# A change to a kernel

A Trainium2 kernel in Tile. Each change is traced through the code before it is run; then its result is given, and at the end why.

## The inputs

From the reference program:

~~~python
D_MODEL = 1024
BATCH = 1
SEQ = 256
DEPTH = 2
CTX_LEN = 256
GRID_W = 64
EPS = 1e-6
CONV_W = D_MODEL // 4
CONV_K = 31
MLSTM_DH = 64
MLSTM_W = D_MODEL // 4
MLSTM_HEADS = MLSTM_W // MLSTM_DH
MLSTM_CHUNK = 64
DIFF_DH = 64
DIFF_DV = 2 * DIFF_DH
DIFF_W = D_MODEL // 2
DIFF_HEADS = DIFF_W // DIFF_DV
MIX_W = CONV_W + MLSTM_W + DIFF_W
Q_BLOCK = 128
ROPE_BASE = 10000.0
AXIS_ROT = DIFF_DH // 2
IN_SIZES = (2 * CONV_W, MLSTM_W, MLSTM_W, MLSTM_W, MLSTM_W, 4 * MLSTM_HEADS, 2 * DIFF_HEADS * DIFF_DH, 2 * DIFF_HEADS * DIFF_DH, DIFF_W)
IN_W = sum(IN_SIZES)
PEER_HEADS = 8
PEER_DK = 128
N_KEYS = 128
N_EXPERTS = N_KEYS * N_KEYS
PEER_TOPK = 16
TOKEN_BLOCK = 128
kernel_name = "hybrid_conv_mlstm_diffattn_peer_block"
_drawn_inputs = setup_inputs
def setup_inputs(seed: int = 0) -> dict:
    key = jax.random.key(seed)
    ks = jax.random.split(key, 24)
    f32 = jnp.float32
    def nrm(k, shape, scale):
        return jax.random.normal(k, shape, f32) * scale
    gate_offset = jnp.array([0.0, 3.0, 0.0, 3.0], f32)[None, :, None]
    return {
        "x": nrm(ks[0], (BATCH, SEQ, D_MODEL), 1.0),
        "c": nrm(ks[1], (BATCH, D_MODEL), 1.0),
        "ctx": nrm(ks[2], (BATCH, CTX_LEN, D_MODEL), 1.0),
        "c_ctx": nrm(ks[3], (D_MODEL,), 1.0),
        "ada_w": nrm(ks[4], (DEPTH, D_MODEL, 6 * D_MODEL), 0.5 * D_MODEL ** -0.5),
        "ada_b": nrm(ks[5], (DEPTH, 6 * D_MODEL), 0.02),
        "norm1_g": 1.0 + nrm(ks[6], (DEPTH, D_MODEL), 0.02),
        "norm2_g": 1.0 + nrm(ks[7], (DEPTH, D_MODEL), 0.02),
        "w_in": nrm(ks[8], (DEPTH, D_MODEL, IN_W), D_MODEL ** -0.5),
        "conv_w": nrm(ks[9], (DEPTH, CONV_K, 1, CONV_W), CONV_K ** -0.5),
        "conv_b": nrm(ks[10], (DEPTH, CONV_W), 0.02),
        "conv_ln_g": 1.0 + nrm(ks[11], (DEPTH, CONV_W), 0.02),
        "conv_ln_b": nrm(ks[12], (DEPTH, CONV_W), 0.02),
        "mlstm_gate_b": gate_offset + nrm(ks[13], (DEPTH, 4, MLSTM_HEADS), 0.5),
        "mlstm_norm_g": 1.0 + nrm(ks[14], (DEPTH, MLSTM_DH), 0.02),
        "diff_lambda": nrm(ks[15], (DEPTH, 4, DIFF_DH), 0.1),
        "diff_norm_g": 1.0 + nrm(ks[16], (DEPTH, DIFF_DV), 0.02),
        "w_out": nrm(ks[17], (DEPTH, MIX_W, D_MODEL), MIX_W ** -0.5),
        "peer_wq": nrm(ks[18], (DEPTH, D_MODEL, PEER_HEADS * PEER_DK), D_MODEL ** -0.5),
        "peer_keys": nrm(ks[19], (DEPTH, PEER_HEADS, 2, N_KEYS, PEER_DK // 2), (PEER_DK // 2) ** -0.5),
        "peer_u": nrm(ks[20], (DEPTH, N_EXPERTS, D_MODEL), D_MODEL ** -0.5),
        "peer_v": nrm(ks[21], (DEPTH, N_EXPERTS, D_MODEL), PEER_HEADS ** -0.5),
        "final_g": 1.0 + nrm(ks[22], (D_MODEL,), 0.02),
    }
def setup_inputs(seed=0):
    import zlib
    import numpy as np
    out = dict(_drawn_inputs(seed))
    spreads = {}
    factors = {'norm1_g': 5.138,
     'norm2_g': 4.378,
     'conv_b': 7.519,
     'conv_ln_g': 8.0,
     'conv_ln_b': 8.0,
     'mlstm_norm_g': 8.0,
     'diff_lambda': 8.0,
     'diff_norm_g': 7.298,
     'final_g': 2.828}
    for name, (base, spread) in spreads.items():
        noise = np.random.default_rng([zlib.crc32(name.encode()), seed]).standard_normal(out[name].shape)
        drawn = base * np.exp(spread * noise) if base else spread * noise
        out[name] = jnp.asarray(drawn.astype(out[name].dtype))
    for name, factor in factors.items():
        out[name] = (out[name] * factor).astype(out[name].dtype)
    return out
~~~

## The kernel

This version passes the check below. Parts that the changes do not touch are left out, as marked.

~~~python
import math
from contextlib import ExitStack
import concourse.bass as bass
import concourse.tile as tile
from concourse import mybir
F32 = mybir.dt.float32
F32R = mybir.dt.float32r
BF = mybir.dt.bfloat16
I32 = mybir.dt.int32
U32 = mybir.dt.uint32
AF = mybir.ActivationFunctionType
OP = mybir.AluOpType
AX = mybir.AxisListType
D = 1024
T = 256
NB = 8
DEPTH = 2
EPS = 1e-6
CONV_K = 31
NEG = -3.0e38
SPLIT = 3072.0
TG = 32
TT = 512
NPRE = (128, 104)
RATE = (((1, 3), (5, 8)), ((1, 2), (9, 8)))
UB = (5, 8)
UR = (2, 4)
VB = (5, 6)
VR = (2, 3)
AB = (6, 4)
SPREAD = (('ap', 'as', 'ap', 'ds'), ('as', 'ds'))
LAG = (16, 4)
HB = 4
LO = ('p', 'p')
ORDER = ('kmcvkk0k123', 'kmcvkk0k123')
NSUM = 4
MORE = (4, 6)
WB = 5
BUFS = ({"r256": 7, "p256": 3, "c512": 1, "o512": 2, "l512": 4, "s512": 2, "y512": 2, "d512": 4, "t256": 2, "z8": 8},
        {"r256": 12, "p256": 4, "c256": 2, "o256": 2, "l256": 8, "s256": 4, "y256": 4, "d512": 6, "t256": 2, "z8": 12})
SMALLS = (("ada_b", (48,)), ("norm1_g", (NB,)), ("norm2_g", (NB,)), ("conv_w", (2, CONV_K)), ("conv_b", (2,)),
          ("conv_ln_g", (2,)), ("conv_ln_b", (2,)), ("gate_b", (1,)), ("mlstm_norm_g", (1,)), ("diff_norm_g", (1,)))
SMALL = sum(math.prod(k) for _, k in SMALLS)
BLK_A, BLK_MQ, BLK_MK, BLK_MO, BLK_MG, BLK_DQ, BLK_DK = 0, 4, 6, 8, 10, 11, 15
class Net:
    def __init__(self, ctx, tc, I, out):
        self.tc, self.nc, self.I, self.out = tc, tc.nc, I, out
        self.const = ctx.enter_context(tc.tile_pool(name="const", bufs=1))
        self.act = ctx.enter_context(tc.tile_pool(name="act", bufs=1))
        self.wts = ctx.enter_context(tc.tile_pool(name="wts", bufs=2))
        self.dram = ctx.enter_context(tc.tile_pool(name="dram", bufs=1, space=bass.MemoryType.DRAM))
    def ps(self, tag="f"):
        return self.psum.tile([128, 512], F32, name=tag, tag=tag, bufs=self.pbufs[tag])
    def w(self, cols, name, dt=F32, parts=128, fam="r"):
        size = next(k for k in (8, 256, 512, 1024) if k >= cols)
        tag = f"{fam}{size}"
        return self.work.tile([parts, cols], dt, name=name, tag=tag, bufs=self.bufs.get(tag, 1))
    def setup(self):
        nc, C, I = self.nc, self.const, self.I
        self.x = C.tile([128, NB, TT], F32, name="x")
        self.cc = C.tile([128, NB, 2], F32, name="cc")
        nc.sync.dma_start(self.cc, I["cc"])
        for k in range(0, NB, 2):
            nc.gpsimd.dma_start(self.x[:, k:k + 2], I["x"][:, k:k + 2])
        sg = C.tile([128, NB, 2], F32, name="ccs")
        nc.scalar.activation(sg, self.cc, AF.Sigmoid)
        nc.vector.tensor_mul(self.cc, self.cc, sg)
        ji = self.act.tile([128, 128], I32, name="ji", tag="hl")
        nc.gpsimd.iota(ji, pattern=[[1, 128]], base=0, channel_multiplier=-1)
        self.ident = C.tile([128, 128], F32, name="ident")
        nc.vector.tensor_scalar(self.ident, ji, 0.0, None, op0=OP.is_equal)
        self.iota = C.tile([128, 128], F32, name="iota")
        nc.gpsimd.iota(self.iota, pattern=[[1, 128]], base=0, channel_multiplier=0,
                       allow_small_or_imprecise_dtypes=True)
        self.rank = C.tile([128, 17], BF, name="rank")
        nc.vector.tensor_copy(self.rank, self.iota[:, :17])
        self.ones = C.tile([128, 128], F32, name="ones")
        nc.vector.memset(self.ones, 1.0)
        self.blk = C.tile([128, 128], F32, name="blk")
        nc.vector.memset(self.blk, 0.0)
        for s in range(2):
            nc.vector.memset(self.blk[64 * s:64 * s + 64, 64 * s:64 * s + 64], 1.0)
        self.rsx = C.tile([128, TT], F32, name="rsx")
        self.eps = C.tile([128, 1], F32, name="eps")
        nc.vector.memset(self.eps, EPS)
        self.zero = C.tile([64, 1], F32, name="zero")
        nc.vector.memset(self.zero, 0.0)
        self.perm = C.tile([128, 128], F32, name="perm")
        nc.gpsimd.dma_start(self.perm, I["c_perm"])
        self.rope = C.tile([128, 2, T], F32, name="rope")
        nc.gpsimd.dma_start(self.rope, I["c_rope"])
        self.sel = C.tile([128, 64], F32R, name="sel")
        nc.vector.tensor_add(self.sel, self.ident[:, :64], self.ident[:, 64:])
        self.selp = C.tile([128, 4, 128], F32R, name="selp")
        for d in range(2):
            for b in range(2):
                for s in range(2):
                    r = 32 * d + 2 * b + s
                    nc.vector.tensor_copy(self.selp[:, 2 * d + b, 64 * s:64 * s + 64],
                                          self.sel[:, r:r + 1].to_broadcast([128, 64]))
        self.fg = C.tile([128, NB], F32, name="fg")
        nc.gpsimd.dma_start(self.fg, I["final_g"])
    def layer_small(self, l):
        nc, I = self.nc, self.I
        P = {}
        small = self.const.tile([128, SMALL], F32, name=f"small{l}")
        nc.sync.dma_start(small, I["small"][l])
        k = 0
        for name, shape in SMALLS:
            n = int(math.prod(shape))
            P[name] = small[:, k:k + n]
            if len(shape) == 2:
                P[name] = P[name].rearrange("p (a b) -> p a b", a=shape[0])
            k += n
        lp = self.wts.tile([128, D], F32, name="wt", tag="wt", bufs=2)[:, :256].rearrange("p (a b) -> p a b", a=4)
        src = I["diff_lambda"]
        nc.sync.dma_start(lp, bass.AP(tensor=src.tensor, offset=src.offset + l * 256,
                                        ap=[[0, 128], [64, 4], [1, 64]]))
        nc.vector.tensor_mul(lp[:, 0::2, :], lp[:, 0::2, :], lp[:, 1::2, :])
        dt = self.const.tile([128, 2], F32, name=f"lpd{l}")
        nc.vector.tensor_reduce(dt, lp[:, 0::2, :], axis=AX.X, op=OP.add)
        self.lam_exp = nc.scalar.activation(dt, dt, AF.Exp)
        P["lam"] = self.const.tile([128, 1], F32, name=f"lam{l}")
        li = 0.8 - 0.6 * math.exp(-0.3 * l)
        nc.vector.scalar_tensor_tensor(P["lam"], dt[:, 0:1], float(li), dt[:, 1:2], op0=OP.add, op1=OP.subtract)
        nc.vector.tensor_scalar(P["diff_norm_g"], P["diff_norm_g"], float(1.0 - li), None, op0=OP.mult)
        P["mod"] = self.const.tile([128, 48, 2], F32, name=f"mod{l}")
        return P
    def ada_acc(self, acc, wt, c, cols):
        for s in range(2):
            a = acc[:, s, :cols]
            k = self.cc[:, c, s:s + 1]
            if c == 0:
                self.nc.vector.tensor_scalar(a, wt[:, :cols], k, None, op0=OP.mult)
            else:
                self.nc.vector.scalar_tensor_tensor(a, wt[:, :cols], k, a, op0=OP.mult, op1=OP.add)
    def ada_cols(self, red, acc, n, tag):
        for s in range(2):
            for m in range(0, n, 4):
                w = min(4, n - m)
                pt = self.ps(tag)[:, :w * 128]
                for k in range(w):
                    self.nc.tensor.transpose(pt[:, k * 128:(k + 1) * 128], acc[:, s, (m + k) * 128:(m + k + 1) * 128],
                                             self.ident)
                self.nc.vector.tensor_reduce(red[:, m:m + w, s], pt.rearrange("p (c k) -> p c k", c=w), axis=AX.X, op=OP.add)
    def ada_out(self, l, P, w, red):
        nc = self.nc
        mod = P["mod"][:, w * NB:(w + 1) * NB, :]
        nc.vector.tensor_add(mod, red, P["ada_b"][:, w * NB:(w + 1) * NB, None].to_broadcast([128, NB, 2]))
        if w in (1, 4):
            a = P["A%d" % w] = self.const.tile([128, 2, NB], F32, name=f"A{w}{l}")
            for s in range(2):
                nc.vector.scalar_tensor_tensor(a[:, s], mod[:, :, s], 1.0, P["norm1_g" if w == 1 else "norm2_g"],
                                               op0=OP.add, op1=OP.mult)
    def red(self):
        return self.const.tile([128, NB, 2], F32, name="red", tag="red", bufs=2)
    def condition(self):
        nc = self.nc
        cb = self.adap.tile([128, 2, D], F32, name="cb", tag="ada")
        src = self.I["cond"]
        nc.sync.dma_start(cb, bass.AP(tensor=src.tensor, offset=src.offset, ap=[[0, 128], [D, 2], [1, D]]))
        for s in range(2):
            sg = self.wts.tile([128, D], F32, name="sg", tag="wt", bufs=2)
            nc.scalar.activation(sg, cb[:, s], AF.Sigmoid)
            nc.vector.tensor_mul(cb[:, s], cb[:, s], sg)
        return cb
    def ada(self, l, P, w, cb, src):
        red = self.red()
        for b in range(NB):
            wt = self.wts.tile([128, D], F32, name="wa", tag="wt", bufs=2)
            self.nc.sync.dma_start(wt, src[b])
            for s in range(2):
                trash = self.wts.tile([128, D], BF, name="wtr", tag="whi", bufs=WB)
                self.tc.keep_in_program_order(self.nc.vector.scalar_tensor_tensor(
                    trash, wt, 1.0, cb[:, s], op0=OP.mult, op1=OP.mult, accum_out=red[:, b, s:s + 1]))
                yield
        self.ada_out(l, P, w, red)
    def ada_half(self, l, P, w, acc, tags, banks, ctag):
        nc = self.nc
        parts = [(512, 1024)] if len(banks) == 1 else [(384, 512), (512, 1024)]
        H = parts[0][0] // 128
        row = [self.ps(t)[0:2, :b - a] for t, (a, b) in zip(banks, parts)]
        for c2 in range(0, NB, 2):
            self.nada += 1
            w2 = self.frontp.tile([128, 2, D], F32, name="w2", tag=tags[self.nada % len(tags)])
            nc.sync.dma_start(w2, self.I["ada_w"][c2 * 128:(c2 + 2) * 128, w * D:(w + 1) * D].rearrange(
                "(c p) d -> p c d", p=128))
            for c in (c2, c2 + 1):
                wt = w2[:, c - c2]
                self.ada_acc(acc, wt, c, 128 * H)
                for r, (a, b) in zip(row, parts):
                    nc.tensor.matmul(r, self.cc[:, c, :], wt[:, a:b], start=c == 0, stop=c == NB - 1)
        red = self.red()
        rows = []
        for r in row:
            t = self.w(512, "row", parts=2, fam="d")[:, :r.shape[-1]]
            nc.scalar.activation(t, r, AF.Copy)
            rows += [t[:, m:m + 128] for m in range(0, r.shape[-1], 128)]
        self.ada_cols(red, acc, H, ctag)
        ps = self.ps(ctag)
        for m, r in enumerate(rows):
            nc.tensor.transpose(ps[:, 2 * m:2 * m + 2], r, self.ident[:2, :2])
        nc.vector.tensor_copy(red[:, H:, :], ps[:, :2 * (NB - H)].rearrange("p (c s) -> p c s", s=2))
        self.ada_out(l, P, w, red)
    def wsplit(self, src):
        nc = self.nc
        wt = self.wts.tile([128, D], F32, name="wt", tag="wt", bufs=2)
        nc.sync.dma_start(wt, src.rearrange("p a b -> p (a b)"))
        r = []
        for k in range(2):
            hi = self.wts.tile([128, 512], F32R, name="whi", tag="whi", bufs=WB)
            lo = self.wts.tile([128, 512], F32R, name="wlo", tag="wlo", bufs=WB)
            raw = wt[:, k * 512:(k + 1) * 512]
            nc.scalar.activation(hi, raw, AF.Copy)
            nc.gpsimd.tensor_sub(lo, raw, hi)
            r.append((hi, lo))
        return r
    def log_exp(self, after=None):
        load = lambda: self.nc.scalar.preload_act_table_set("natural_log_exp_and_others")
        if after is None:
            load()
        else:
            with self.tc.issue_after(after.ins):
                load()
    def rsqrt(self, t, scale, y, a):
        nc = self.nc
        nc.scalar.activation(y, t, AF.Ln, scale=float(scale), bias=self.eps)
        nc.vector.tensor_scalar(t, t, float(scale), float(EPS), op0=OP.mult, op1=OP.add)
        nc.scalar.activation(y, y, AF.Exp, scale=-0.5)
        nc.vector.tensor_mul(a, y, y)
        nc.vector.scalar_tensor_tensor(a, a, -0.5, t, op0=OP.mult, op1=OP.mult)
        nc.vector.scalar_tensor_tensor(y, a, 1.5, y, op0=OP.add, op1=OP.mult)
        return y
    def sumsq(self, chunks, mat, ps, sqs):
        nc = self.nc
        for k, ch in enumerate(chunks):
            sq = sqs[k]() if callable(sqs[k]) else sqs[k]
            nc.scalar.activation(sq, ch, AF.Square)
            nc.tensor.matmul(ps, mat, sq, start=k == 0, stop=k == len(chunks) - 1)
        return ps
    def norm1(self, v, mat, scale, tag, fam):
        n = v.shape[-1]
        sq, y = self.w(n, "sq", fam=fam), self.w(n, "y", fam=fam)
        return self.rsqrt(self.sumsq([v], mat, self.ps(tag)[:, :n], [sq]), scale, y, sq)
    def pair(self):
        return [self.act.tile([128, NB, TT], F32R, name=n, tag=n) for n in ("hh", "hl")]
    def halves(self, c0):
        return [(o, slice(o, o + T), 0 if o else 1) for o in (0, T) if o >= c0]
    def norm_stat(self, c0):
        r = {}
        for o, t, _ in self.halves(c0):
            ps = self.ps()[:, :T]
            sq = lambda: self.w(T, "sq")
            self.sumsq([self.x[:, c, t] for c in range(NB)], self.ones, ps, [sq] * NB)
            r[o] = self.rsqrt(ps, 1.0 / D, self.w(T, "y"), sq())
        return r
    def norm_mod(self, c0, rs, A, B):
        nc = self.nc
        hh, hl = self.pair()
        for c in range(NB):
            for o, t, s in self.halves(c0):
                u = self.w(T, "nm", fam="r")
                nc.vector.tensor_mul(u, self.x[:, c, t], rs[o])
                nc.scalar.activation(u, u, AF.Identity, bias=B[:, c, s:s + 1], scale=A[:, s, c:c + 1])
                nc.gpsimd.tensor_scalar(hh[:, c, t], u, 1.0, 0.0, op0=OP.mult, op1=OP.add)
                nc.vector.tensor_sub(hl[:, c, t], u, hh[:, c, t])
        return hh, hl
    def proj(self, src, h, c0):
        ws = self.wsplit(src)
        hh, hl = h
        ps = self.ps()
        o = ps[:, :TT - c0]
        for c in range(NB):
            wh, wl = ws[c // 4]
            k = slice(c % 4 * 128, c % 4 * 128 + 128)
            self.nc.tensor.matmul(o, wh[:, k], hh[:, c, c0:], start=c == 0, stop=False)
            self.nc.tensor.matmul(o, wh[:, k], hl[:, c, c0:], start=False, stop=False)
            self.nc.tensor.matmul(o, wl[:, k], hh[:, c, c0:], start=False, stop=c == NB - 1)
        return o
    def projg(self, src, h, c0, tags):
        hh, hl = h
        out = [self.ps(t)[:, :TT - c0] for t in tags]
        for cp in range(NB // 2):
            for k, (wh, wl) in enumerate(self.wsplit(src[cp])):
                c = 2 * cp + k
                for b, o in enumerate(out):
                    m = slice(b * 128, b * 128 + 128)
                    self.nc.tensor.matmul(o, wh[:, m], hh[:, c, c0:], start=c == 0, stop=False)
                    self.nc.tensor.matmul(o, wh[:, m], hl[:, c, c0:], start=False, stop=False)
                    self.nc.tensor.matmul(o, wl[:, m], hh[:, c, c0:], start=False, stop=c == NB - 1)
        return out
    def projv(self, src, h):
        hh, hl = h
        ws = self.wsplit(src[0]) + self.wsplit(src[1])
        out = []
        for tt in range(4):
            t = slice(tt * 128, tt * 128 + 128)
            if tt % 2 == 0:
                out.append(self.ps())
            o = out[-1][:, (tt % 2) * 256:(tt % 2) * 256 + 256]
            for c in range(NB):
                wh, wl = (w[:, (c % 2) * 256:(c % 2) * 256 + 256] for w in ws[c // 2])
                self.nc.tensor.matmul(o, hh[:, c, t], wh, start=c == 0, stop=False)
                self.nc.tensor.matmul(o, hh[:, c, t], wl, start=False, stop=False)
                self.nc.tensor.matmul(o, hl[:, c, t], wh, start=False, stop=c == NB - 1)
        return [p.rearrange("p (t e) -> p t e", t=2) for p in out]
    def rot(self, ps, dst, scale=1.0):
        nc = self.nc
        t = self.w(T, "rp_t", fam="p")
        nc.scalar.activation(t, ps, AF.Copy, scale=scale)
        sw = self.ps()
        nc.tensor.matmul(sw[:, :T], self.perm, t, start=True, stop=True)
        u = self.w(T, "rp_u", fam="p")
        nc.vector.tensor_mul(u, sw[:, :T], self.rope[:, 1, :])
        nc.gpsimd.tensor_mul(t, t, self.rope[:, 0, :])
        nc.vector.tensor_add(dst, t, u)
    def front(self, l, P, c0, late):
        nc, I, F = self.nc, self.I, self.frontp
        n = TT - c0
        ns = n // T
        mod = P["mod"]
        if l == 0:
            self.nada = 0
            for w, rtag in ((1, ("a", "f")), (0, ("m", "m"))):
                self.ada_half(0, P, w, F.tile([128, 2, 512], F32, name="ada", tag="PT", bufs=2),
                              ("v", "vx", "kT", "qT"), rtag, "d")
                if w == 1:
                    rs = self.norm_stat(0)
        if l:
            rs = {o: self.rsx[:, t] for o, t, _ in self.halves(0)}
        h = self.norm_mod(0, rs, P["A1"], mod[:, 0:NB])
        W = I["w_t"][l]
        K = self.K = {}
        first = self.projg(I["w_first"][l, 0], h, 0, ("f", "f", "f", "d"))
        rows = self.gate_rows(P, first[0], K)
        vx = K["vx"] = F.tile([128, 4, 4, 128], F32, name="vx", tag="vx")
        for hh in range(4):
            o = 64 * (1 - hh % 2)
            nc.gpsimd.memset(vx[:, :, hh, o:o + 64], 1.0)
        km = K["km"] = F.tile([128, 2, TT], F32, name="km", tag="km")
        mq = K["mq"] = F.tile([128, 2, n], F32, name="mq", tag="mq")
        og = K["og"] = F.tile([128, 2, n], F32, name="og")
        v = K["v"] = F.tile([128, 4, 512], F32, name="v", tag="v")
        up = F.tile([128, 2, ns, T + 30], F32, name="up")
        nc.gpsimd.memset(up[:, :, :, 0:15], 0.0)
        nc.gpsimd.memset(up[:, :, :, T + 15:T + 30], 0.0)
        for b in range(2):
            sg = self.w(n, "sg", fam="c")
            nc.scalar.activation(sg, first[1 + b][:, c0:], AF.Sigmoid)
            val = self.proj(W[BLK_A + 1], h, c0) if b else first[3][:, c0:]
            nc.vector.tensor_mul(up[:, b, :, 15:T + 15],
                                 val.rearrange("p (s t) -> p s t", t=T),
                                 sg.rearrange("p (s t) -> p s t", t=T))
        for b in range(2):
            last = nc.scalar.activation(og[:, b], self.proj(W[BLK_MO + b], h, c0), AF.Sigmoid)
        self.log_exp(last)
        if late:
            late()
        for b in range(2):
            nc.scalar.activation(km[:, b], self.proj(W[BLK_MK + b], h, 0), AF.Copy, scale=0.125)
        for b in range(2):
            nc.scalar.activation(mq[:, b], self.proj(W[BLK_MQ + b], h, c0), AF.Copy)
        for k, p in enumerate(self.projv(I["w_v"][l, 0], h)):
            pv = p.rearrange("p t (a b e) -> p t a b e", b=2, e=64)
            for tt in range(2):
                for b in range(2):
                    nc.scalar.activation(vx[:, 2 * k + tt, b::2, 64 * b:64 * b + 64], pv[:, tt, :, b, :], AF.Copy)
        kT = K["kT"] = F.tile([128, 4, TT], F32, name="kT", tag="kT")
        qT = K["qT"] = F.tile([128, 4, n], F32, name="qT", tag="qT")
        def keys(b):
            pk = self.proj(W[BLK_DK + b], h, 0)
            nc.scalar.activation(kT[:, b, :T], pk[:, :T], AF.Copy)
            self.rot(pk[:, T:], kT[:, b, T:])
            pq = self.proj(W[BLK_DQ + b], h, c0)
            if c0 == 0:
                nc.scalar.activation(qT[:, b, :T], pq[:, :T], AF.Copy, scale=0.125)
            self.rot(pq[:, T - c0:TT - c0], qT[:, b, T - c0:], 0.125)
        def values():
            for k in range(2):
                for t2, p in enumerate(self.projv(I["w_v"][l, 1 + k], h)):
                    nc.scalar.activation(v[:, 2 * t2:2 * t2 + 2, 256 * k:256 * k + 256], p, AF.Copy)
        seen = 0
        for s in ORDER[l]:
            if s == "m":
                self.mlstm(P, K, rows, c0)
            elif s == "c":
                cy = self.conv(P, up, n)
# ... lines 388 to 392 left out
            else:
                self.diff(P, K, int(s), c0)
        hh, hl = m = self.pair()
        for c, t in enumerate(cy + [og[:, b] for b in range(2)] + [qT[:, b] for b in range(4)]):
            nc.gpsimd.tensor_scalar(hh[:, c, c0:], t, 1.0, 0.0, op0=OP.mult, op1=OP.add)
            nc.vector.tensor_sub(hl[:, c, c0:], t, hh[:, c, c0:])
        x = self.x
        sums = {}
        tots = {o: self.w(T, "tot", fam="t") for o, _, _ in self.halves(c0)}
        for c in range(NB):
            if c % 4 == 0:
                blocks = self.projg(I["w_out"][l, c // 4], m, c0, ("f", "f", "f", "d"))
            ps = blocks[c % 4]
            for o, t, s in self.halves(c0):
                xs = x[:, c, t]
                nc.vector.scalar_tensor_tensor(xs, ps[:, o - c0:o - c0 + T], mod[:, 2 * NB + c, s:s + 1], xs,
                                               op0=OP.mult, op1=OP.add)
                if c == 0:
                    nc.scalar.activation(tots[o], xs, AF.Square)
                    continue
                sq = self.w(T, "sq", fam="r")
                nc.scalar.activation(sq, xs, AF.Square)
                if c < NSUM:
                    nc.vector.tensor_add(tots[o], tots[o], sq)
                if c == NSUM - 1:
                    sums[o] = self.ps("m")[:, :T]
                    nc.tensor.matmul(sums[o], self.ones, tots[o], start=True, stop=c == NB - 1)
                if c >= NSUM:
                    nc.tensor.matmul(sums[o], self.ones, sq, start=False, stop=c == NB - 1)
        rs = {o: self.rsqrt(sums[o], 1.0 / D, self.w(T, "y"), self.w(T, "sq")) for o in sums}
        return self.norm_mod(c0, rs, P["A4"], mod[:, 3 * NB:4 * NB])
    def conv(self, P, up, n):
        nc = self.nc
        ys = [self.frontp.tile([128, n], F32, name=f"cy{b}") for b in range(2)]
        for b in range(2):
            y = ys[b].rearrange("p (s t) -> p s t", t=T)
            nc.vector.tensor_scalar(y, up[:, b, :, 0:T], P["conv_w"][:, b, 0:1], P["conv_b"][:, b:b + 1],
                              op0=OP.mult, op1=OP.add)
            for k in range(1, CONV_K):
                nc.vector.scalar_tensor_tensor(y, up[:, b, :, k:k + T], P["conv_w"][:, b, k:k + 1], y,
                                         op0=OP.mult, op1=OP.add)
        mu = self.ps("a")[:, :n]
        for b in range(2):
            nc.tensor.matmul(mu, self.ones, ys[b], start=b == 0, stop=b == 1)
        for b in range(2):
            nc.vector.scalar_tensor_tensor(ys[b], mu, -1.0 / 256.0, ys[b], op0=OP.mult, op1=OP.add)
        split = lambda t: t.rearrange("p (s t) -> p s t", t=T)
        yv = [split(y) for y in ys]
        sq, y = (up[:, b, :, 0:T] for b in range(2))
        rs = self.rsqrt(self.sumsq(yv, self.ones, split(self.ps("a")[:, :n]), [sq, y]), 1.0 / 256.0, y, sq)
        for b in range(2):
            nc.vector.tensor_mul(yv[b], yv[b], rs)
            nc.vector.tensor_scalar(ys[b], ys[b], P["conv_ln_g"][:, b:b + 1], P["conv_ln_b"][:, b:b + 1],
                                    op0=OP.mult, op1=OP.add)
            sg = self.w(n, "sg", fam="c")
            last = nc.scalar.activation(sg, ys[b], AF.Sigmoid)
            nc.vector.tensor_mul(ys[b], ys[b], sg)
        self.log_exp(last)
        return ys
    def gate_rows(self, P, ps, K):
        nc, F = self.nc, self.frontp
        T1 = F.tile([128, 4, TT], F32, name="gr1", tag="v")
        T2 = F.tile([64, 4, TT], F32, name="gr2", tag="vx")
        G = T1[:, 0]
        Fg, e, u = (T1[0:64, k] for k in (1, 2, 3))
        r, L, Bl, M = (T2[:, k] for k in range(4))
        nc.vector.tensor_scalar(G, ps, P["gate_b"][:, 0:1], None, op0=OP.add)
        nc.vector.tensor_copy(Fg, G[64:128])
        ig = G[0:64]
        nc.scalar.activation(e, Fg, AF.Abs)
        nc.scalar.activation(e, e, AF.Exp, scale=-1.0)
        nc.vector.tensor_scalar(u, e, 1.0, None, op0=OP.add)
        nc.scalar.activation(L, u, AF.Ln)
        nc.vector.tensor_scalar(r, u, -1.0, None, op0=OP.add)
        nc.vector.tensor_sub(r, e, r)
        nc.scalar.activation(u, L, AF.Exp, scale=-1.0)
        nc.vector.tensor_mul(r, r, u)
        nc.vector.tensor_add(L, L, r)
        nc.vector.scalar_tensor_tensor(L, Fg, 0.0, L, op0=OP.min, op1=OP.subtract)
        lh, ll, ih, il = e, u, r, Fg
        def split(hi, lo, v):
            nc.vector.tensor_scalar(hi, v, SPLIT, None, op0=OP.add)
            nc.vector.tensor_scalar(hi, hi, SPLIT, None, op0=OP.subtract)
            nc.vector.tensor_sub(lo, v, hi)
        split(lh, ll, L)
        split(ih, il, ig)
        def scan(dst, src, op):
            for d in range(2):
                p = slice(32 * d, 32 * d + 32)
                z = (lambda a: self.zero[p].to_broadcast([32, a.shape[1]])) if op == OP.add else (lambda a: a)
                if d == 0:
                    nc.vector.tensor_tensor_scan(dst[p], src[p], z(src[p]), 0.0, op0=op, op1=op)
                else:
                    for o, init in ((0, 0.0), (T, dst[p, 0:1])):
                        a = src[p, o:o + T][:, ::-1]
                        nc.vector.tensor_tensor_scan(dst[p, o:o + T][:, ::-1], a, z(a), init, op0=op, op1=op)
# ... lines 489 to 499 left out
        rows = F.tile([128, 2, TT], F32R, name="rows")
        nc.scalar.activation(rows[:64], out, AF.Copy)
        nc.vector.tensor_sub(rows[64:], out, rows[:64])
        K["ah"] = F.tile([128, 4, 64], F32, name="ah")
        K["ea"] = F.tile([128, 4, 64], F32, name="ea")
        pt = self.ps("m")
# ... lines 506 to 529 left out
    def mlstm(self, P, K, rows, c0):
# ... lines 531 to 535 left out
        for b in range(2):
            dabs = [self.w(n, "ml_dab", fam="l") for _ in range(2)]
            nus = [self.w(n, "ml_nu", fam="l") for _ in range(2)]
            for hh in range(2):
# ... lines 540 to 542 left out
                for d in range(2):
# ... lines 544 to 547 left out
                    E = self.frontp.tile([128, 2 * n + 2 * T - 128], F32, name="E", tag="E", bufs=2)
# ... lines 549 to 577 left out
                        nc.tensor.matmul(np_[:, lead[i] + a:lead[i] + b2], K["vx"][:, i, h, :],
                                         Es[d][:, offs[i] + a:offs[i] + b2], start=k == 0, stop=k == len(parts) - 1)
# ... lines 580 to 595 left out
    def diff(self, P, K, h, c0):
# ... lines 597 to 599 left out
        for s in (["c"] if c0 == 0 else []) + ["l"]:
# ... lines 601 to 603 left out
            PT = self.frontp.tile([128, 4, 2, 128], F32, name="df_PT", tag="PT", bufs=2)
# ... lines 605 to 611 left out
                    nc.tensor.matmul(sp, K["qT"][q, h, t0:t0 + 128], K["kT"][q, h, :kw], start=True, stop=True)
# ... lines 613 to 632 left out
        nc.vector.scalar_tensor_tensor(K["qT"][:, h], o, P["diff_norm_g"][:, 0:1], rs, op0=OP.mult, op1=OP.mult)
    def route(self, l, h, c0, Gd):
        nc, I = self.nc, self.I
        n = TT - c0
        area = ExitStack()
        self.area = area.enter_context(self.tc.tile_pool(name=f"topk{l}", bufs=1))
        qT = self.area.tile([128, 8, n], F32, name="rt_q")
# ... lines 640 to 642 left out
        keys = self.area.tile([128, 8, 128], F32, name="rt_keys")
        nc.sync.dma_start(keys, I["peer_keys"][l])
        R = lambda name, shape, dt=F32, bufs=2: self.area.tile(shape, dt, name="rt_" + name, tag="rt_" + name, bufs=bufs)
        Q = lambda name, shape, dt=F32: self.routep.tile(shape, dt, name="rt_" + name, tag="rt_" + name, bufs=n // 128)
# ... lines 647 to 649 left out
            def top16(vals, vi, ii, w):
                tmp = R("tmp", [128, 256])[:, :w]
                nc.vector.max(vi[:, 0:8], vals)
                nc.vector.max_index(ii[:, 0:8], vi[:, 0:8], vals)
                nc.vector.match_replace(tmp, vi[:, 0:8], vals, NEG)
                nc.vector.max(vi[:, 8:16], tmp)
                nc.vector.max_index(ii[:, 8:16], vi[:, 8:16], tmp)
# ... lines 657 to 711 left out
        def turn(sl):
# ... lines 713 to 723 left out
            return sT, ni, sg
        def spread(tt, sT, ni, sg):
            iota = self.iotap[:, None, :].to_broadcast([128, 4, 128])
            for gq in range(128 // TG):
# ... lines 728 to 769 left out
        self.area = area.enter_context(self.tc.tile_pool(name=f"spread{l}", bufs=1))
# ... lines 771 to 777 left out
    def usplit(self, raw, name, pool, bufs, lo_eng):
        nc = self.nc
        r = []
        for k in range(2):
            hi = pool.tile([128, 512], F32R, name=name + "h", tag=name + "h", bufs=bufs)
            lo = pool.tile([128, 512], F32R, name=name + "l", tag=name + "l", bufs=bufs)
            nc.scalar.activation(hi, raw[:, k * 512:(k + 1) * 512], AF.Copy)
            lo_eng.tensor_sub(lo, raw[:, k * 512:(k + 1) * 512], hi)
            r.append((hi, lo))
        return r
    def inner(self, l, h, c0, j, per, pool, S, lo_eng):
        nc = self.nc
        hh, hl = h
        n = TT - c0
        u = pool.tile([128, D], F32, name="u", tag="u", bufs=UR[l])
        nc.sync.dma_start(u, self.I["peer_u"][l, j])
        if j % per == 0:
            S["ph"] = self.psum.tile([128, 512], F32, name="h", tag="h", bufs=2)
# ... lines 796 to 804 left out
        a = pool.tile([128, 512], F32, name="ga", tag="ga", bufs=3)
        self.gelu = nc.scalar.activation(a, S["ph"], AF.Gelu)
        return a
    def peer(self, l, P, h, c0, npre, side):
        nc, I, tc = self.nc, self.I, self.tc
        n = TT - c0
        per = 512 // n
        NG = n // TG
        Gd = self.dram.tile([128, NG, 128, TG], F32, name=f"G{l}")
        Ad = self.dram.tile([npre // per, 128, 512], F32, name=f"act{l}")
        S = {}
        ups = ExitStack()
        pool = ups.enter_context(tc.tile_pool(name=f"expu{l}", bufs=2))
        with ExitStack() as rs:
            self.psum = rs.enter_context(tc.tile_pool(name=f"psr{l}", bufs=5, space=bass.MemoryType.PSUM))
            self.pbufs = {"f": 5}
            self.iotap = self.psum.tile([128, 128], F32, name="iotap", bufs=1)
            nc.vector.tensor_copy(self.iotap, self.iota)
            self.routep = rs.enter_context(tc.tile_pool(name=f"route{l}", bufs=1))
            def early():
                for j in range(npre):
                    a = self.inner(l, h, c0, j, per, pool, S, nc.gpsimd if LO[l][j % len(LO[l])] == "p" else nc.vector)
                    if a is not None:
                        nc.sync.dma_start(Ad[j // per], a)
                    yield
# ... lines 830 to 842 left out
        with ExitStack() as vs:
            self.psum = vs.enter_context(tc.tile_pool(name=f"psv{l}", bufs=2, space=bass.MemoryType.PSUM))
            self.pbufs = {"f": 2}
            X = vs.enter_context(tc.tile_pool(name=f"expv{l}", bufs=2))
            if l == 0:
                self.adap = vs.enter_context(tc.tile_pool(name="adap", bufs=1))
            self.outer(l, P, h, c0, npre, Gd, Ad, pool, X, S, side)
        ups.close()
    def outer(self, l, P, h, c0, npre, Gd, Ad, pool, X, S, side):
        nc, I = self.nc, self.I
        n = TT - c0
        per = 512 // n
        nt = n // 128
        V = I["peer_v"][l].rearrange("(i j) d -> i j d", j=128)
        bank = lambda k: self.psum.tile([128, 512], F32, name=f"acc{k}", tag=f"acc{k}", bufs=1)
        acc = [bank(k) for k in range(2 * nt)]
        st = {}
        def weights(n2):
            if n2 % 2 == 0:
                st["g"] = X.tile([128, n // TG, 4, TG], F32, name="g", tag="g")
                nc.sync.dma_start(st["g"], Gd[:, :, 2 * n2:2 * n2 + 4, :])
            r = []
            for m in range(2 // per):
                bank = n2 * (2 // per) + m
                if bank * per < npre:
                    a = X.tile([128, 512], F32, name="gb", tag="gb", bufs=AB[l])
                    nc.sync.dma_start(a, Ad[bank])
                else:
                    a = st.pop(("a", bank))
                j4 = (bank * per) % 4
                av = a.rearrange("p (j a b) -> p j a b", j=per, b=TG)
                g = st["g"][:, :, j4:j4 + per, :].rearrange("p a j b -> p j a b")
                nc.vector.tensor_mul(av, av, g)
                wh = X.tile([128, 512], F32R, name="wh", tag="wh", bufs=2 * (2 // per))
                wl = X.tile([128, 512], F32R, name="wl", tag="wl", bufs=2 * (2 // per))
                nc.scalar.activation(wh, a, AF.Copy)
                nc.vector.tensor_sub(wl, a, wh)
                for k in range(per):
                    r.append((wh[:, k * n:(k + 1) * n], wl[:, k * n:(k + 1) * n]))
            st["w", n2] = r
        def values(j):
            v = X.tile([128, D], F32, name="v", tag="v", bufs=VR[l])
            nc.sync.dma_start(v, V[:, j, :])
            return self.usplit(v, "v", X, VB[l], nc.vector)
        def second(n2):
            ws = st.pop(("w", n2))
            for jj in range(2):
# ... lines 890 to 893 left out
                for tt in order:
                    t = slice(tt * 128, tt * 128 + 128)
                    for k in range(2):
                        A = acc[2 * tt + k]
# ... lines 898 to 903 left out
        def finish(tt, k):
            s = 0 if c0 + tt * 128 >= T else 1
            t = slice(c0 + tt * 128, c0 + tt * 128 + 128)
            sq = self.wts.tile([128, 512], F32, name="sq", tag="wlo", bufs=WB)
            o = pool.tile([128, 512], F32, name="ga", tag="ga", bufs=3)
            nc.scalar.activation(o, acc[2 * tt + k], AF.Copy)
            if nt > 2:
                pt = bank(2 * tt + k)
                if k == 1:
                    st["ss", tt] = bank(2 * tt)[:, :128]
            else:
                pt = self.ps()
                if k == 0:
                    st["ss", tt] = self.psum.tile([128, 128], F32, name="ss", tag="h", bufs=2)
            for c in range(4):
                nc.tensor.transpose(pt[:, c * 128:(c + 1) * 128], o[:, c * 128:(c + 1) * 128], self.ident)
            for c in range(4):
                xs = self.x[:, 4 * k + c, t]
                nc.vector.scalar_tensor_tensor(xs, pt[:, c * 128:(c + 1) * 128],
                                               P["mod"][:, 5 * NB + 4 * k + c, s:s + 1], xs, op0=OP.mult, op1=OP.add)
            nc.scalar.activation(sq.rearrange("p (c t) -> p c t", c=4), self.x[:, 4 * k:4 * k + 4, t], AF.Square)
            st["sq", tt, k] = sq
# ... lines 926 to 932 left out
            if l == DEPTH - 1:
                if k == 0:
                    st["ys", tt] = self.wts.tile([128, NB, 128], F32, name="ys", tag="wt", bufs=2)
                ys = st["ys", tt]
                b = slice(4 * k, 4 * k + 4)
                eng.tensor_mul(ys[:, b], self.x[:, b, t], self.fg[:, b, None].to_broadcast([128, 4, 128]))
            if k == 0:
                return
            self.rsqrt(ss, 1.0 / D, self.rsx[:, t], sq[:, :128])
            if l == DEPTH - 1:
                for b in (slice(0, 4), slice(4, 8)):
                    eng.tensor_mul(ys[:, b], ys[:, b], self.rsx[:, None, t].to_broadcast([128, 4, 128]))
                    nc.sync.dma_start(self.out[:, b, tt * 128:tt * 128 + 128], ys[:, b])
        early, late, seq = list(range(npre // 4)), list(range(npre // 4, 32)), []
        for k in range(32):
# ... lines 948 to 967 left out
    def run(self):
        nc, tc = self.nc, self.tc
        self.setup()
        P = [self.layer_small(l) for l in range(DEPTH)]
        self.log_exp(self.lam_exp)
        for l in range(DEPTH):
            c0 = 0 if l < DEPTH - 1 else T
            with ExitStack() as fs:
                self.psum = fs.enter_context(tc.tile_pool(name=f"psf{l}", bufs=1, space=bass.MemoryType.PSUM))
                self.pbufs = {"f": 3, "d": 2, "m": 2, "a": 1}
                self.frontp = fs.enter_context(tc.tile_pool(name=f"front{l}", bufs=1))
                self.work = self.frontp
                self.bufs = BUFS[l]
                def late():
                    for w in (2, 4, 3):
                        self.ada_half(0, P[0], w, self.frontp.tile([128, 2, 512], F32, name="ada", tag="PT", bufs=2),
                                      ("kT", "qT"), ("a",), "a")
                h = self.front(l, P[l], c0, late if l == 0 else None)
            def side():
                if l == 0:
                    cb = self.condition()
                    yield
                    for k, (ll, w) in enumerate([(0, 5)] + [(1, w) for w in range(6)]):
                        yield from self.ada(ll, P[ll], w, cb, self.I["ada_t"][k])
            self.peer(l, P[l], h, c0, NPRE[l], side())
def _layout(inp):
    import numpy as np
    f = {k: np.asarray(v) for k, v in inp.items()}
    ca = np.ascontiguousarray
    def feat(a):
        return ca(a.reshape(T, NB, 128).transpose(2, 1, 0))
    def cols(a, n):
        return ca(a.reshape(DEPTH, n, 128).transpose(0, 2, 1))
    def wblk(w):
        return ca(w.reshape(DEPTH, NB, 128, -1, 128).transpose(0, 3, 2, 1, 4))
    def grp(w):
        return ca(w.reshape(DEPTH, 4, 2, 128, -1, 4, 128).transpose(0, 4, 1, 3, 2, 5, 6)).reshape(DEPTH, -1, 4, 128, NB, 128)
    A = {}
    A["x"] = ca(np.concatenate([feat(f["ctx"][0]), feat(f["x"][0])], -1))
    A["cc"] = ca(np.stack([f["c"][0], f["c_ctx"]], -1).reshape(NB, 128, 2).transpose(1, 0, 2))
    A["final_g"] = ca(f["final_g"].reshape(NB, 128).T)
    A["ada_b"] = cols(f["ada_b"], 48)
    A["norm1_g"] = cols(f["norm1_g"], NB)
    A["norm2_g"] = cols(f["norm2_g"], NB)
    A["conv_w"] = ca(f["conv_w"].reshape(DEPTH, CONV_K, 2, 128).transpose(0, 3, 2, 1))
    for k in ("conv_b", "conv_ln_g", "conv_ln_b"):
        A[k] = cols(f[k], 2)
    gb = np.zeros((DEPTH, 128, 1), np.float32)
    w = f["w_in"]
# ... lines 1017 to 1021 left out
    A["mlstm_norm_g"] = ca(np.tile(f["mlstm_norm_g"], (1, 2))[:, :, None])
# ... lines 1023 to 1050 left out
def kernel(**inputs):
# ... lines 1052 to 1055 left out
    arrays, I = {}, {}
    for name, a in _layout(inputs).items():
        arrays[f"in_{name}"] = a
        I[name] = nc.dram_tensor(f"in_{name}", a.shape, mybir.dt.from_np(a.dtype), kind="ExternalInput").ap()
    out = nc.dram_tensor("out_0", (128, NB, T), F32, kind="ExternalOutput").ap()
# ... lines 1061 to 1067 left out
~~~

## The check

Each version is built for the chip and then run in the instruction-level simulator with its race detector on. The run must end, and the outputs must be finite and agree with the reference within bounds. A version can fail by a data race, a semaphore race, a deadlock, NaN or inf, wrong values, a read of memory that it has not written, or a refusal by the build. The simulator fills memory that was never written with NaN and refuses most reads of bytes that still belong to an earlier tile. Tile gives a tile its slot at its first write; tiles of one tag take their slots in the order in which the code first writes them, while other ready work may be reordered; a deadlock over slots is found when the kernel is built.

## Change 1, to the kernel above

~~~diff
--- before.py
+++ after.py
@@ -58,17 +58,20 @@
     def setup(self):
         nc, C, I = self.nc, self.const, self.I
         self.x = C.tile([128, NB, TT], F32, name="x")
-        self.cc = C.tile([128, NB, 2], F32, name="cc")
-        nc.sync.dma_start(self.cc, I["cc"])
+        cc = self.act.tile([128, 2, NB, 2], F32, name="cc", tag="hh")
+        nc.sync.dma_start(cc[:, 0], I["cc"])
         for k in range(0, NB, 2):
             nc.gpsimd.dma_start(self.x[:, k:k + 2], I["x"][:, k:k + 2])
-        sg = C.tile([128, NB, 2], F32, name="ccs")
-        nc.scalar.activation(sg, self.cc, AF.Sigmoid)
-        nc.vector.tensor_mul(self.cc, self.cc, sg)
+        nc.scalar.activation(cc[:, 1], cc[:, 0], AF.Sigmoid)
+        self.ccp = C.tile([128, NB, 32], F32, name="ccp")
+        nc.vector.memset(self.ccp, 0.0)
+        nc.vector.tensor_mul(self.ccp[:, :, 0:2], cc[:, 0], cc[:, 1])
         ji = self.act.tile([128, 128], I32, name="ji", tag="hl")
         nc.gpsimd.iota(ji, pattern=[[1, 128]], base=0, channel_multiplier=-1)
         self.ident = C.tile([128, 128], F32, name="ident")
         nc.vector.tensor_scalar(self.ident, ji, 0.0, None, op0=OP.is_equal)
+        self.sel4 = C.tile([128, 2], F32, name="sel4")
+        nc.vector.tensor_reduce(self.sel4, self.ident.rearrange("p (j q) -> p q j", q=32)[:, 0:2, :], axis=AX.X, op=OP.add)
         self.iota = C.tile([128, 128], F32, name="iota")
         nc.gpsimd.iota(self.iota, pattern=[[1, 128]], base=0, channel_multiplier=0,
                        allow_small_or_imprecise_dtypes=True)
@@ -126,23 +129,6 @@
         nc.vector.tensor_scalar(P["diff_norm_g"], P["diff_norm_g"], float(1.0 - li), None, op0=OP.mult)
         P["mod"] = self.const.tile([128, 48, 2], F32, name=f"mod{l}")
         return P
-    def ada_acc(self, acc, wt, c, cols):
-        for s in range(2):
-            a = acc[:, s, :cols]
-            k = self.cc[:, c, s:s + 1]
-            if c == 0:
-                self.nc.vector.tensor_scalar(a, wt[:, :cols], k, None, op0=OP.mult)
-            else:
-                self.nc.vector.scalar_tensor_tensor(a, wt[:, :cols], k, a, op0=OP.mult, op1=OP.add)
-    def ada_cols(self, red, acc, n, tag):
-        for s in range(2):
-            for m in range(0, n, 4):
-                w = min(4, n - m)
-                pt = self.ps(tag)[:, :w * 128]
-                for k in range(w):
-                    self.nc.tensor.transpose(pt[:, k * 128:(k + 1) * 128], acc[:, s, (m + k) * 128:(m + k + 1) * 128],
-                                             self.ident)
-                self.nc.vector.tensor_reduce(red[:, m:m + w, s], pt.rearrange("p (c k) -> p c k", c=w), axis=AX.X, op=OP.add)
     def ada_out(self, l, P, w, red):
         nc = self.nc
         mod = P["mod"][:, w * NB:(w + 1) * NB, :]
@@ -153,7 +139,7 @@
                 nc.vector.scalar_tensor_tensor(a[:, s], mod[:, :, s], 1.0, P["norm1_g" if w == 1 else "norm2_g"],
                                                op0=OP.add, op1=OP.mult)
     def red(self):
-        return self.const.tile([128, NB, 2], F32, name="red", tag="red", bufs=2)
+        return self.adap.tile([128, NB, 2], F32, name="red", tag="red", bufs=2)
     def condition(self):
         nc = self.nc
         cb = self.adap.tile([128, 2, D], F32, name="cb", tag="ada")
@@ -175,33 +161,27 @@
                     trash, wt, 1.0, cb[:, s], op0=OP.mult, op1=OP.mult, accum_out=red[:, b, s:s + 1]))
                 yield
         self.ada_out(l, P, w, red)
-    def ada_half(self, l, P, w, acc, tags, banks, ctag):
-        nc = self.nc
-        parts = [(512, 1024)] if len(banks) == 1 else [(384, 512), (512, 1024)]
-        H = parts[0][0] // 128
-        row = [self.ps(t)[0:2, :b - a] for t, (a, b) in zip(banks, parts)]
+    def ada_rows(self, l, P, w, tags, tag, ctag):
+        nc = self.nc
+        bank = self.ps(tag)
         for c2 in range(0, NB, 2):
             self.nada += 1
             w2 = self.frontp.tile([128, 2, D], F32, name="w2", tag=tags[self.nada % len(tags)])
             nc.sync.dma_start(w2, self.I["ada_w"][c2 * 128:(c2 + 2) * 128, w * D:(w + 1) * D].rearrange(
                 "(c p) d -> p c d", p=128))
-            for c in (c2, c2 + 1):
-                wt = w2[:, c - c2]
-                self.ada_acc(acc, wt, c, 128 * H)
-                for r, (a, b) in zip(row, parts):
-                    nc.tensor.matmul(r, self.cc[:, c, :], wt[:, a:b], start=c == 0, stop=c == NB - 1)
-        red = self.red()
-        rows = []
-        for r in row:
-            t = self.w(512, "row", parts=2, fam="d")[:, :r.shape[-1]]
-            nc.scalar.activation(t, r, AF.Copy)
-            rows += [t[:, m:m + 128] for m in range(0, r.shape[-1], 128)]
-        self.ada_cols(red, acc, H, ctag)
-        ps = self.ps(ctag)
-        for m, r in enumerate(rows):
-            nc.tensor.transpose(ps[:, 2 * m:2 * m + 2], r, self.ident[:2, :2])
-        nc.vector.tensor_copy(red[:, H:, :], ps[:, :2 * (NB - H)].rearrange("p (c s) -> p c s", s=2))
-        self.ada_out(l, P, w, red)
+            for k in range(2):
+                for e in range(2):
+                    q = 64 * e + 32 * k
+                    nc.tensor.matmul(bank[q:q + 32, :], self.ccp[:, c2 + k, :], w2[:, k, 512 * e:512 * e + 512],
+                                     start=c2 == 0, stop=c2 == NB - 2)
+        row = self.w(512, "row", fam="d")
+        nc.scalar.activation(row, bank, AF.Copy)
+        ps = self.ps(ctag)[:, :2 * NB]
+        for m in range(NB):
+            q = slice(64 * (m // 4), 64 * (m // 4) + 64)
+            nc.tensor.matmul(ps[:, 2 * m:2 * m + 2], row[q, m % 4 * 128:m % 4 * 128 + 128], self.sel4[q, :],
+                             start=True, stop=True)
+        self.ada_out(l, P, w, ps.rearrange("p (c s) -> p c s", s=2))
     def wsplit(self, src):
         nc = self.nc
         wt = self.wts.tile([128, D], F32, name="wt", tag="wt", bufs=2)
@@ -321,9 +301,8 @@
         mod = P["mod"]
         if l == 0:
             self.nada = 0
-            for w, rtag in ((1, ("a", "f")), (0, ("m", "m"))):
-                self.ada_half(0, P, w, F.tile([128, 2, 512], F32, name="ada", tag="PT", bufs=2),
-                              ("v", "vx", "kT", "qT"), rtag, "d")
+            for w, rtag in ((1, "a"), (0, "m")):
+                self.ada_rows(0, P, w, ("v", "vx", "kT", "qT"), rtag, "d")
                 if w == 1:
                     rs = self.norm_stat(0)
         if l:
@@ -980,8 +959,7 @@
                 self.bufs = BUFS[l]
                 def late():
                     for w in (2, 4, 3):
-                        self.ada_half(0, P[0], w, self.frontp.tile([128, 2, 512], F32, name="ada", tag="PT", bufs=2),
-                                      ("kT", "qT"), ("a",), "a")
+                        self.ada_rows(0, P[0], w, ("kT", "qT"), "a", "a")
                 h = self.front(l, P[l], c0, late if l == 0 else None)
             def side():
                 if l == 0:
~~~

### Trace

1. The diff, hunk by hunk.
- `setup`, first hunk: `self.cc` and `sg` leave `const`; `cc` [128, 2, 8, 2] goes to `act` under tag "hh"; new `ccp` [128, 8, 32] and `sel4` [128, 2] in `const`.
- `ada_acc` and `ada_cols` removed.
- `red`: pool changes from `const` to `self.adap`.
- `ada_half` becomes `ada_rows`: one PSUM tile `bank`, four 32-partition outputs, `row` under "d512", eight matmuls into `ps`.
- `front`: bank tags "a", "m", ctag "d"; the "PT" accumulator goes.
- `late`: tags "a", "a".

2. `cc` under tag "hh", one slot. The DMA writes `cc[:, 0]`, the Sigmoid writes `cc[:, 1]`, `tensor_mul` reads both. The next "hh" tile is first written in `norm_mod`, which needs `A1`, which needs `ccp`, so `cc` is finished by then and the slot passes on without a cycle. No printed line still names `self.cc`.

3. `ccp`: `memset(self.ccp, 0.0)` covers all 8 × 32 columns, then columns 0:2 receive c·sigmoid(c), both on VectorE and on one tile, so the dependency is tracked. Columns 2..31 are written zeros. From `np.stack([f["c"][0], f["c_ctx"]], -1)`, column 0 is c and column 1 is c_ctx, the same order as the old `self.cc[:, c, :]`.

4. `sel4`: column index of `ident` = 32j + q. The view "p q j" cut to q in 0:2 and summed over j gives sel4[p, s] = 1 when p mod 32 = s. So column 0 has ones at partitions 0, 32, 64, 96 and column 1 at 1, 33, 65, 97. Dim 0 stays the partition; steps 1 and 32 are inside the row. `ident` is written on the line before.

5. Does `self.adap` exist when `red()` runs? The only caller left is `ada`, reached through `side()` when l == 0. `side` is handed to `outer`, called after `self.adap = vs.enter_context(...)`; `condition` already allocates from that pool at the generator's first step. Readers of `red` are in `ada_out` at the end of each `ada`, in the same generator as the readers of `cb`. The lines that drive the generator (948 to 967) are left out. Growth is 2 × 64 bytes in `adap`; `ccp` adds 1024 bytes per partition to `const` against about 256 removed. The total cannot be formed from the printed lines.

6. First matmul loop, `q = 64 * e + 32 * k`.
- c2 = 0: (k0,e0) → partitions 0:32, chunk 0, columns 0:512; (k0,e1) → 64:96, chunk 0, 512:1024; (k1,e0) → 32:64, chunk 1; (k1,e1) → 96:128, chunk 1. All have `start` true.
- c2 = 2, 4: same four targets, chunks 2/3 and 4/5, no flag.
- c2 = 6 = NB − 2: chunks 6/7, `stop` true.
Shapes: lhsT [128, 32], rhs [128, 512], output [32, 512] fp32 = 2 KiB, one bank.

7. Do four open groups in one bank clear each other's bits? The Trainium skill, "PSUM — Partial Sum Buffer", states that a starting matmul clears the bits of the bank only on the quadrants it writes, and that groups in different quadrants of one bank are independent. Each output has M = 32 and starts at 0, 32, 64 or 96, exactly one quadrant. At c2 = 2 every quadrant still has the bits its own start set, so it adds.

8. Is this a bank collision between TensorE writes? The same page separates the cases: different column tiles may use one bank on disjoint partitions together, different row tiles may not. Here every matmul contracts over partitions 0:128 and differs only in output partition, so these are column tiles. All 128 × 512 elements of `bank` are written, rows 2..31 of each quadrant with zeros, so `activation(row, bank, AF.Copy)` reads nothing unwritten.

9. Second loop, values. `row[q, ...]` with q = 0:64 for m = 0..3 and 64:128 for m = 4..7; rhs `sel4[q, :]` starts on the same partition. For m = 0: out[j, s] = row[s, j] + row[32 + s, j], the even and odd chunk sums for feature j. For m = 5: row[64 + s, 128 + j] + row[96 + s, 128 + j], feature 512 + 128 + j = 5·128 + j. The layout [p, c, s] matches `ada_b`. Each matmul starts and stops its own group on columns 2m:2m+2; a later start clears bits, not data, and nothing accumulates. The arithmetic is right.

10. Second loop, ordering. K = 64 here. Matmuls m = 0..3 take operands from partitions 0:64, m = 4..7 from 64:128. The Trainium skill, "TensorE: Matmul & The Clock Gate", states that the row position of a tile follows the start partition of the operands, and that matmuls in distinct row groups run concurrently, starting a few ns apart. So m = 3 is row tile 0 and m = 4 is row tile 64. Both write `ps = self.ps(ctag)[:, :2 * NB]`: one tile, one bank, all four quadrants (M = 128), columns 6:8 and 8:10.

11. What separates m = 3 from m = 4? Both wait on the Copy that wrote `row` and on the slot of `ps`. The columns are disjoint, so no data dependency joins them. Tile gives two TensorE instructions queue order only, and a PSUM tile per row tile is what keeps such writes apart; here one tile serves both. Matmuls start and end in program order, but that order does not stop them overlapping. By the rule in step 8, row tiles may not share a bank at once and software must synchronise them; at one or two fp32 columns the measured effect was silently wrong sums. No printed line puts a wait between `m = 3` and `m = 4`. This is an unordered pair of writes to one bank × quadrant, first met in `ada_rows` for w = 1, on tag "d".

12. The removed code had no such pair: its transposes all read `r` from partitions 0:2 with `self.ident[:2, :2]`, one row tile.

13. Slots in `late`, tag "a" with one buffer: `bank` is released after the Copy, and `ps` is first written by matmuls that need `row` anyway. The next `bank` waits for `ada_out`'s `tensor_add`, which needs `ps` and `ada_b`, the latter loaded in `layer_small`. The "kT"/"qT" tiles are freed by the four matmuls of their trip. The chain is linear, with no cycle.

14. `ada_out` now reads PSUM: `tensor_add(mod, red, ada_b...)` has one PSUM input and one SBUF input, legal on VectorE. `row` is [128, 512] fp32, 2 KiB per partition as before, with 4 buffers of "d512".

15. Weighing. Values, written bits, slots and operand rules close in steps 2 to 9, 13 and 14. The open fault is step 11: writes from row tiles 0 and 64 into the same PSUM bank with only queue order between them, present in all five calls and on every schedule. A refusal by the build over space or the output at partition 96 is possible but not shown by printed lines. The forecast is a PSUM bank conflict reported as a data race at the first `ada_rows` call.

Verdict before the run: it fails with a data race (chance of passing: 27 in 100).

### Result

The version failed with a data race.

~~~text
PsumBankConflict: PSUM bank conflict (core 0): PE WRITE(d_173) and the earlier PE WRITE(d_173) both use PSUM bank 1, partitions 0-31, and nothing orders them: the earlier instruction is PE instruction #36 and engine PE is only synchronized with PE instructions through #30. PSUM collision: two Tensor Engine matmuls from different row tiles (stationary operands at SBUF partitions 0 and 64, tiling mode 64x128) write the same PSUM bank quadrant (partitions 0-127 and 0-127) without ordering. The PE array runs different row tiles of one tiling mode concurrently; on trn2 this is NRT error 1004 (PSUM_COLLISION) at 4 or more fp32 columns per matmul and silently wrong sums at 1-2 columns.
Prior Instruction I-177 :  PE Matmult out=[dt.float32@d_173_set+6:[[512, 128], [1, 2]]] in=[dt.float32@sel4_81_set:[[2, 64], [1, 2]], dt.float32@row_171_set+384:[[512, 64], [1, 128]]] start_tensor_calc=True stop_tensor_calc=True tile_size=(64, 128) tile_position=(0, 0) 
Current Instruction I-178 :  PE Matmult out=[dt.float32@d_173_set+8:[[512, 128], [1, 2]]] in=[dt.float32@sel4_81_set+128:[[2, 64], [1, 2]], dt.float32@row_171_set+32768:[[512, 64], [1, 128]]] start_tensor_calc=True stop_tensor_calc=True tile_size=(64, 128) tile_position=(64, 0) 
  Fil
~~~

## Trying a fix

Step 11 found it: I-177 is `m = 3` and I-178 is `m = 4`, row tiles 0 and 64, writing columns 6 and 8 of `d_173`. All eight matmuls need one row tile; a `sel4` that zeroes the other half permits 128 partitions, with no extra bank.

~~~diff
--- before.py
+++ after.py
@@ -71,6 +71,8 @@
         self.ident = C.tile([128, 128], F32, name="ident")
         nc.vector.tensor_scalar(self.ident, ji, 0.0, None, op0=OP.is_equal)
-        self.sel4 = C.tile([128, 2], F32, name="sel4")
-        nc.vector.tensor_reduce(self.sel4, self.ident.rearrange("p (j q) -> p q j", q=32)[:, 0:2, :], axis=AX.X, op=OP.add)
+        self.sel4 = C.tile([128, 2, 2], F32, name="sel4")
+        for e in range(2):
+            nc.vector.tensor_reduce(self.sel4[:, e], self.ident[:, 64 * e:64 * e + 64].rearrange("p (j q) -> p q j", q=32)[:, 0:2, :],
+                                    axis=AX.X, op=OP.add)
         self.iota = C.tile([128, 128], F32, name="iota")
         nc.gpsimd.iota(self.iota, pattern=[[1, 128]], base=0, channel_multiplier=0,
@@ -179,6 +181,5 @@
         ps = self.ps(ctag)[:, :2 * NB]
         for m in range(NB):
-            q = slice(64 * (m // 4), 64 * (m // 4) + 64)
-            nc.tensor.matmul(ps[:, 2 * m:2 * m + 2], row[q, m % 4 * 128:m % 4 * 128 + 128], self.sel4[q, :],
+            nc.tensor.matmul(ps[:, 2 * m:2 * m + 2], row[:, m % 4 * 128:m % 4 * 128 + 128], self.sel4[:, m // 4, :],
                              start=True, stop=True)
         self.ada_out(l, P, w, ps.rearrange("p (c s) -> p c s", s=2))
~~~

Slice `e` of `sel4` has ones only at partitions 64e + s and 64e + 32 + s, so each sum keeps its two terms. The other half of `row` is written and finite, and adds zeros. All eight matmuls now span 128 partitions, one row tile. `sel4` grows by eight bytes per partition. A later fault hidden by the first stop, above all in `late` or `side`, is the remaining risk; a pass is likelier. Chance of passing: 85 in 100.

The patched version passed the check.

The run passed, though not on a chip. It confirms the whole patch, whose two hunks work only together. The fault is cured: the eight matmuls now share a row tile; the rest of the change stays. "All eight matmuls need one row tile" is too strong: a PSUM tile per row tile would also do. "columns 6 and 8" are the first of 6:8 and 8:10. For the check, no other printed line of the change needs mending.

## Why change 1 failed

The rule that decides the case comes from the Trainium skill, "PSUM — Partial Sum Buffer": different row tiles may not use one bank at once, and software must synchronise them. Queue order is all that Tile gives such a pair. The page measured silently wrong sums at the width that these matmuls have, so on a chip the sums could be wrong too.

The lines before the change were safe because neither kind of transpose crossed row tiles: those of `r` all read from partition 0, and those of `acc` in `ada_cols` read all 128 partitions.

The trace in hindsight. Steps 10 and 11 decided it: they named the pair, its row tiles and the tag, and the run bore them out. Step 12 is false in a detail: it says that the removed transposes all read `r`, but those of the removed `ada_cols` read `acc` over all 128 partitions; its conclusion, that the removed code had no such pair, holds. Step 5 left the driving of `side()` to left-out lines; the patched version keeps `red` in `self.adap` unchanged and passes. The doubts in step 15, space and the output at partition 96, are settled for the build: the failing version built and ran. The patched version keeps the first loop, so the check accepts the four quadrant groups of steps 7 and 8; they were not run on a chip. The trace named no second fault, and the run showed none.

To carry over. When matmuls with fewer than 128 contraction rows write one PSUM tile, list the start partition of each matmul's operands. Different start partitions are different row tiles, and disjoint output columns in the same bank and quadrant do not keep them apart.
